# A change to a kernel

A Trainium2 kernel in raw Bass. Each change is traced through the code before it is run; then its result is given, and at the end why.

## The inputs

From the reference program:

~~~python
D_MODEL = 1024
BATCH = 1
SEQ = 128
DEPTH = 2
DEC_BATCH = 1
DEC_SEQ = 128
PAST_LEN = 128
GRID_W = 64
HEAD_DIM = 64
N_MOD = 6
RMS_EPS = 1e-6
N_ATTN_LAYERS = (DEPTH + 1) // 2
N_REC_LAYERS = DEPTH // 2
A_HEADS = D_MODEL // (2 * HEAD_DIM)
A_KV_HEADS = A_HEADS // 4
WINDOW = 128
ROPE_BASE = 10000.0
QBLK = 128
B_HEADS = D_MODEL // (2 * HEAD_DIM)
NA_ROWS = 8
NA_COLS = 16
C_DIM = D_MODEL // 2
C_SHORT = 3
C_EMB = 33
C_FFN = 64
HYENA_MIN_DECAY = math.log(1e-2) / 1.5
HYENA_MAX_DECAY = math.log(1e-2) / 0.3
D_KDIM = 128
D_VDIM = 128
D_HEADS = (D_MODEL // 2) // D_VDIM
D_CHUNK = 32
N_EXPERTS = 64
TOP_K = 8
D_EXPERT = 256
D_SHARED = 256
ROUTE_SCALE = 2.5
MOE_BLK = 128
A_Q = A_HEADS * HEAD_DIM
A_KV = A_KV_HEADS * HEAD_DIM
B_W = B_HEADS * HEAD_DIM
ATTN_SPLITS = (A_Q, A_KV, A_KV, B_W, B_W, B_W)
ATTN_IN = A_Q + 2 * A_KV + 3 * B_W
D_KTOT = D_HEADS * D_KDIM
D_VTOT = D_HEADS * D_VDIM
REC_SPLITS = (3 * C_DIM, D_KTOT, D_KTOT, D_KTOT, D_VTOT, D_VTOT)
~~~

The reference program's inputs, by name, type and shape:

~~~text
x_prompt: float32 [1, 128, 1024]
x_sample: float32 [1, 128, 1024]
cache_a_k: float32 [1, 1, 128, 2, 64]
cache_a_v: float32 [1, 1, 128, 2, 64]
cache_b_k: float32 [1, 1, 128, 8, 64]
cache_b_v: float32 [1, 1, 128, 8, 64]
state_d_fwd: float32 [1, 1, 4, 128, 128]
state_d_bwd: float32 [1, 1, 4, 128, 128]
c: float32 [1, 1024]
c_ctx: float32 [1024]
w_ada: float32 [2, 1024, 6144]
b_ada: float32 [2, 6144]
norm_mix: float32 [2, 1024]
norm_ffn: float32 [2, 1024]
w_in_attn: float32 [1, 1024, 2304]
w_out_attn: float32 [1, 1024, 1024]
sink_a: float32 [1, 8]
rpb_b: float32 [1, 8, 15, 31]
w_in_rec: float32 [1, 1024, 4096]
w_out_rec: float32 [1, 1024, 1024]
conv_w: float32 [1, 3, 1536]
conv_b: float32 [1, 1536]
filt_w1: float32 [1, 33, 64]
filt_b1: float32 [1, 64]
filt_w2: float32 [1, 64, 64]
filt_b2: float32 [1, 64]
filt_w3: float32 [1, 64, 64]
filt_b3: float32 [1, 64]
filt_freq: float32 [1, 64]
filt_w4: float32 [1, 64, 1024]
d_skip: float32 [1, 512]
lb_fwd: float32 [2, 512]
lb_bwd: float32 [2, 512]
norm_d: float32 [1, 128]
w_router: float32 [2, 1024, 64]
router_bias: float32 [2, 64]
w_gate: float32 [2, 64, 1024, 256]
w_up: float32 [2, 64, 1024, 256]
w_down: float32 [2, 64, 256, 1024]
ws_gate: float32 [2, 1024, 256]
ws_up: float32 [2, 1024, 256]
ws_down: float32 [2, 256, 1024]
final_norm: float32 [1024]
~~~

## The kernel

This version passes the check below. Parts that the changes do not touch are left out, as marked.

~~~python
from contextlib import ExitStack
import math
import numpy as np
import concourse.bass as bass
from concourse import mybir
F32 = mybir.dt.float32
BF16 = mybir.dt.bfloat16
I32 = mybir.dt.int32
U8 = mybir.dt.uint8
U32 = mybir.dt.uint32
ALU = mybir.AluOpType
ACT = mybir.ActivationFunctionType
AX = mybir.AxisListType.X
P = 128
D = 1024
KC = D // P
G = 2
# ... lines 18 to 27 left out
GRID_W, NA_COLS = 64, 16
NHD = 4
# ... lines 30 to 34 left out
BIG = 1e30
U = 4
STATIC, DOUBLE, QUAD = 2, 2, 24
CAP = {"T": 64, "D": 128, "Q": 32}
def plan():
# ... lines 40 to 42 left out
    for i, kind in enumerate("TQTTTTTTQTDQTDQTTTTTTQTTTTQ"):
# ... lines 44 to 48 left out
STEPS = plan()
NS = len(STEPS)
OWNER = [None] + [s for s, (_, _, m, _) in enumerate(STEPS) for _ in range(m)]
def constants():
# ... lines 53 to 57 left out
    def exponents(back):
        u, x = t[:, None], t[None, :]
        if back:
# ... lines 61 to 93 left out
    cs = np.clip(col - NA_COLS // 2, 0, GRID_W - NA_COLS)
    ok = (col[None, :] >= cs[:, None]) & (col[None, :] < cs[:, None] + NA_COLS)
    out["namask"] = np.where(ok, 0.0, -BIG)
    out["flip"] = (t[:, None] // GRID_W == t[None, :] // GRID_W) & (t[:, None] % GRID_W + t[None, :] % GRID_W == GRID_W - 1)
    out["ones"] = np.ones((P, P))
    out["slot"] = np.broadcast_to(np.arange(1, 2 * P + 1), (P, 2 * P))
# ... lines 100 to 110 left out
def trunk_kernel(nc, A, out, place):
# ... lines 112 to 158 left out
    with ctx:
        def sb(name, shape, dt=F32):
            return ctx.enter_context(nc.sbuf_tensor(name, shape, dt))
        def sem(name):
            return ctx.enter_context(nc.semaphore(name))
# ... lines 164 to 169 left out
        gates = sb("gates", [P, G, 2, D])
# ... lines 171 to 173 left out
        wk = big[:, 20480:32768]
# ... lines 175 to 187 left out
        back = sb("back", [P, G * P], BF16)
        sl = sb("sl", [P, 2])
        flagi = sb("flagi", [P, 1], I32)
        st = sb("st", [P, 32])
# ... lines 192 to 196 left out
        def cs(name, a=0, n=None):
            lo, hi = place[name]
            return cst[:, lo + a:(lo + a + n if n is not None else hi)]
        ident = cs("ident")
# ... lines 201 to 231 left out
        E = wk[:, 0:8192].rearrange("p (r h l t) -> p r h l t", r=2, h=NHD, l=8)
# ... lines 233 to 236 left out
        QK = hT[:, :, :].rearrange("p (b a h) t -> p b a (h t)", b=2, a=2)
        gu_slot = [big[:, k * 4096:(k + 1) * 4096].rearrange("p (a c f) -> p a c f", a=2, c=KC) for k in range(U)]
        d_slot = [big[:, 16384 + k * 2048:16384 + (k + 1) * 2048].rearrange("p (c n) -> p c n", c=2) for k in range(U)]
# ... lines 240 to 248 left out
        perm = wk[0:NE, 11840:11904]
        srt = wk[:, 11904:12160].rearrange("p (g a e) -> p g a e", g=G, a=2)
        eint = wk[:, 12160:12224].bitcast(I32)
        count = wk[:, 12224:12288]
        sT = wk[0:NE, 7424:7936].rearrange("p (g a t) -> p g a t", g=G, a=2)
        split = xn
        left = xn[:, 1, 0:G * NE].rearrange("p (g e) -> p g e", g=G)
        rem = xn[:, 0, :]
        lt = wk[:, 7168:7168 + G * P].rearrange("p (g t) -> p g t", g=G)
# ... lines 258 to 264 stand in the diff
        x_in = sem("x_in")
        small_in, gain_in = sem("small_in"), sem("gain_in")
        cvec_in = sem("cvec_in")
        brow_in, bkeep_in = sem("brow_in"), sem("bkeep_in")
        wt_in = [sem(f"wt_in{s}") for s in range(4)]
        wr_in = sem("wr_in")
        att_in = sem("att_in")
        conv_in = sem("conv_in")
        filt_in = sem("filt_in")
# ... lines 274 to 279 left out
        kv_out, st_out, y_out = sem("kv_out"), sem("st_out"), sem("y_out")
# ... lines 281 to 284 left out
        xn_ready, x_ready = sem("xn_ready"), sem("x_ready")
        xa_ready, half_ready = sem("xa_ready"), sem("half_ready")
        rot_ready, nab_ready = sem("rot_ready"), sem("nab_ready")
        negm_ready, exp_ready, o_ready = sem("negm_ready"), sem("exp_ready"), sem("o_ready")
        split_ready, tok_ready, mask_ready = sem("split_ready"), sem("tok_ready"), sem("mask_ready")
        sh_gu, sh_sg, sh_h, sh_y = (sem(f"sh_{k}") for k in ("gu", "sg", "h", "y"))
        oh_ready, rk_ready = sem("oh_ready"), sem("rk_ready")
        pos_done, key_ready, turned_done, sT_ready = sem("pos_done"), sem("key_ready"), sem("turned_done"), sem("sT_ready")
        perm_ready, srt_done, id_ready = sem("perm_ready"), sem("srt_done"), sem("id_ready")
        hga_filled, hga_ev, hgb_filled, hgb_ev = sem("hga_filled"), sem("hga_ev"), sem("hgb_filled"), sem("hgb_ev")
        gu_done, sg_ready, hid_step, h_ready = sem("gu_done"), sem("sg_ready"), sem("hid_step"), sem("h_ready")
# ... lines 296 to 302 stand in the diff
        hf_ready = sem("hf_ready")
        shf_free, z_ready, y_spec_ready = sem("shf_free"), sem("z_ready"), sem("y_spec_ready")
        lbd_ready, lb_ready, fs_ready, f_ready, lf_ready = (
            sem("lbd_ready"), sem("lb_ready"), sem("fs_ready"), sem("f_ready"), sem("lf_ready"))
        q_ready, sq_ready, sg_gate = sem("q_ready"), sem("sq_ready"), sem("sg_gate")
        k_ready, qk_ready, qc_ready, ko_ready = sem("k_ready"), sem("qk_ready"), sem("qc_ready"), sem("ko_ready")
        oss_ready, oms_ready, g_ready = sem("oss_ready"), sem("oms_ready"), sem("g_ready")
        def cols(w, n):
            v = w.rearrange("(p c) n -> p c n", c=KC)
# ... lines 312 to 318 left out
        T = {k: n for n, k in enumerate(sequence)}
# ... lines 320 to 332 left out
        def slot(n):
# ... lines 334 to 338 left out
        MB = [[banks[(J[f"tok{l}"] + 4 + i) % 8] for i in range(8)] for l in range(2)]
        ACC = [MB[l][3:7] for l in range(2)]
        GUB = [MB[l][0] for l in range(2)]
        TB = [MB[l][1] for l in range(2)]
        YB = [(MB[l][2], MB[l][7]) for l in range(2)]
        def after(eng, s, n):
            if not isinstance(n, int) or n > 0:
                eng.wait_ge(s, n)
# ... lines 347 to 357 left out
        def decayed(eng, lev, which, parts):
# ... lines 359 to 362 left out
            for src, r, k in parts:
                ins = eng.tensor_tensor(par(dst, k), par(glaT[:, src], k), par(E[:, r, :, lev - 1, :], k), ALU.mult)
            return ins
        block = ctx.enter_context(nc.Block())
        @block.sync
        def _(sp):
            sp.dma_start(cvec[:, 0, :], A["c_ctx"].rearrange("(p c) -> p c", c=KC)).then_inc(cvec_in, 16)
            sp.dma_start(cvec[:, 1, :], A["c"].rearrange("a (p c) -> (a p) c", c=KC)).then_inc(cvec_in, 16)
            def load_tiles(a, b, early=()):
                for n in range(a, b):
                    if BEFORE[n] is not None and BEFORE[n] not in early:
                        sp.wait_ge(mm_done, tile_job[BEFORE[n]] + 1)
                    sp.dma_start(slot(n), order[n]).then_inc(wt_in[SLOT[n]], 16)
                    if n == 0:
                        sp.dma_start(cst[:, 0:early_cst], A["cst"][:, 0:early_cst]).then_inc(cst0_in, 16)
                    if n == 1:
                        sp.dma_start(x[:, 0, :], A["x_prompt"][0]).then_inc(x_in, 16)
                        sp.dma_start(x[:, 1, :], A["x_sample"][0]).then_inc(x_in, 16)
                    if n == 4:
                        sp.dma_start(cst[:, early_cst:], A["cst"][:, early_cst:]).then_inc(cst_in, 16)
            def load_gate_up(k, wg, wu, s):
                for i, w in enumerate((wg, wu)):
                    sp.dma_start(gu_slot[k][:, i], w.rearrange("(p c) f -> p c f", c=KC)).then_inc(s, 16)
            def load_down(k, wd, s):
                sp.dma_start(d_slot[k], wd.rearrange("(p c) n -> p c n", c=2)).then_inc(s, 16)
            def of(w, l, e):
                return A[w][l, bass.ds(e, 1)].rearrange("a k n -> (a k) n") if not isinstance(e, int) else A[w][l, e]
            for l in range(2):
                load_tiles(T["in", 1, 3] if l else 0, T["out", l, 1] + 1)
                sp.wait_ge(mm_done, tile_job[T["out", l, 1]] + 1)
                sp.wait_ge(xa_ready, 3 * (l + 1))
                sp.wait_ge(kv_out, 64)
                load_gate_up(0, A["ws_gate"][l], A["ws_up"][l], gu_in[l][0])
                load_down(0, A["ws_down"][l], d_in[l][0])
                for s, (kind, r0, m, n0) in enumerate(STEPS):
                    if s == 1:
                        sp.wait_ge(id_ready, l + 1)
                    ids = [r if r < STATIC else sp.value_load(eint[0:1, r:r + 1], min_val=0, max_val=NE - 1) for r in range(r0, r0 + m)]
                    for q in range(m):
                        n = n0 + q
                        if n == U:
                            sp.wait_ge(sh_gu, l + 1)
                        elif n > U:
                            sp.wait_ge(gu_done, l * NS + OWNER[n - U] + 1)
                        load_gate_up(n % U, of("w_gate", l, ids[q]), of("w_up", l, ids[q]), gu_in[l][n % U])
                    for q in range(m):
                        n = n0 + q
                        if n == U:
                            sp.wait_ge(sh_y, l + 1)
                        elif n > U:
                            sp.wait_ge(y_filled, 2 * (l * NS + OWNER[n - U] + 1))
                        load_down(n % U, of("w_down", l, ids[q]), d_in[l][n % U])
                sp.wait_ge(flag_ready, l + 1)
                ov = OV[l]
                with sp.If(sp.value_load(flagi[0:1, 0:1], min_val=0, max_val=1) > 0):
                    sp.wait_ge(gu_done, (l + 1) * NS)
                    sp.wait_ge(y_filled, 2 * (l + 1) * NS)
                    with sp.Fori(0, NE) as e:
                        sp.wait_ge(ov["y"], 4 * e)
                        load_gate_up(0, of("w_gate", l, e), of("w_up", l, e), ov["in"])
                        load_down(0, of("w_down", l, e), ov["in"])
                    sp.wait_ge(ov["y"], 4 * NE)
# ... lines 425 to 431 stand in the diff
                return src.unsqueeze(0).to_broadcast([P, n])
            pool.memset(cT[:, :, :], 0.0).then_inc(c_ready, 1)
            pool.memset(bkeep, 0.0).then_inc(row_zero, 1)
            for i, (w, l) in enumerate([("norm_mix", 0), ("norm_mix", 1), ("norm_ffn", 0), ("norm_ffn", 1)]):
                pool.dma_start(gain[:, i, :], A[w][l].rearrange("(p c) -> p c", c=KC)).then_inc(gain_in, 16)
            for l in range(2):
                for i, v in enumerate((0, 1, 3, 4)):
                    pool.dma_start(bmod[:, l, i, :], A["b_ada"][l, v * D:(v + 1) * D].rearrange("(p c) -> p c", c=KC)).then_inc(gain_in, 16)
            pool.dma_start(fw1, A["filt_w1"][0]).then_inc(filt_in, 16)
            pool.dma_start(fw2, A["filt_w2"][0]).then_inc(filt_in, 16)
            pool.dma_start(fw3, A["filt_w3"][0]).then_inc(filt_in, 16)
            for i, w in enumerate(("filt_b1", "filt_b2", "filt_b3", "filt_freq")):
# ... lines 444 to 449 left out
            for i, v in enumerate((2, 5)):
# ... lines 451 to 459 left out
            for h in range(8):
                for r in range(2):
                    src = bass.AP(A["rpb_b"].tensor, (h * 15 + 7 - r) * 31 + 15 - (GRID_W - 1), [[1, GRID_W], [31, 2], [1, GRID_W]])
                    pool.dma_start(nab_in[64 * r:64 * r + 64, h, :].rearrange("p (a k) -> p a k", a=2), src).then_inc(att_in, 16)
            pool.dma_start(ck_a, A["cache_a_k"][0, 0].rearrange("t h d -> t (h d)")).then_inc(att_in, 16)
            pool.dma_start(cv_a, A["cache_a_v"][0, 0].rearrange("t h d -> t (h d)")).then_inc(att_in, 16)
            pool.dma_start(ck_b, A["cache_b_k"][0, 0].rearrange("t h d -> t (h d)")).then_inc(att_in, 16)
            pool.dma_start(cv_b, A["cache_b_v"][0, 0].rearrange("t h d -> t (h d)")).then_inc(att_in, 16)
            drained(pool, J["gate", 3, 0])
            pool.dma_start(brow, row(A["b_ada"][0, 5 * D:6 * D], D)).then_inc(brow_in, 16)
# ... lines 470 to 476 stand in the diff
            pool.dma_start(lb1[:, 0:512], row(A["lb_fwd"][1], 512)).then_inc(gla_in, 16)
            pool.dma_start(lb1[:, 512:1024], row(A["lb_bwd"][1], 512)).then_inc(gla_in, 16)
            for i in range(3):
                pool.dma_start(convw[:, i, :], row(A["conv_w"][0, i], 1536)).then_inc(conv_in, 16)
            pool.dma_start(convw[:, 3, :], row(A["conv_b"][0], 1536)).then_inc(conv_in, 16)
            n = 0
            for b in range(3):
                for g in range(G):
                    drained(pool, J["p1", b] + g)
# ... lines 486 to 492 left out
            for r, w in enumerate(("state_d_fwd", "state_d_bwd")):
# ... lines 494 to 498 left out
                    if lev in (1, 5):
                        drained(pool, J["E", g, 7 if lev == 1 else 15])
                    if lev >= 3:
                        pool.wait_ge(mm_done, J["S", g, lev - 2] + 1)
                    decayed(pool, lev, 1, ((1, 0, 0), (2, 1, 1))).then_inc(k_ready, 1)
            keys(0)
            for r, o in enumerate(("new_d_fwd", "new_d_bwd")):
                drained(pool, J["tailS"] + r)
                pool.dma_start(out[o][0, 0].rearrange("h k v -> k h v"),
# ... lines 508 to 518 stand in the diff
        @block.tensor
        def _(pe):
            def turn_group(j0, v, g):
                for half in range(2):
                    bk = fill(pe, j0 + half)
                    for i in range(4):
                        mm = pe.transpose(bk[:, i * P:(i + 1) * P], v[:, g, :].rearrange("p (k c) -> p c k", c=KC)[:, 4 * half + i, :], ident)
                    mm.then_inc(mm_done, 1)
            def transposes(stage, src, ready):
# ... lines 528 to 530 left out
            def project_out(l):
                drained(pe, J[f"oT{l}"] + 3)
                for k, (half, g) in enumerate(OUT):
                    if k == 3:
                        pe.wait_ge(xn_ready, 4 * l + 3)
# ... lines 536 to 538 left out
                    for c in range(KC):
                        mm = pe.matmul(bk[:, :], hT[:, c, g * P:(g + 1) * P], slot(T["out", l, half])[:, c, :],
                                       start=(c == 0), stop=(c == KC - 1))
                    mm.then_inc(mm_done, 1)
            def project_tile(j, n):
                tile_ready(pe, n)
                w = slot(n)
# ... lines 546 to 551 left out
            def ada_tile(i, l):
                bk = fill(pe, J["ada", i, l])
                tile_ready(pe, T["ada", l, i])
                w = slot(T["ada", l, i])
# ... lines 556 to 569 left out
            def ada_gate(i):
# ... lines 571 to 574 left out
                pe.matmul(bk[:, :], cs("spread", g * P, P), ab[v % 2][:, half * 512:half * 512 + 512],
                          start=True, stop=True).then_inc(mm_done, 1)
            def ada_keep(i):
# ... lines 578 to 580 left out
                for half in range(2):
                    r = 2 * ROWS * i + ROWS * half
                    mm = pe.matmul(bk[r:r + ROWS, :], cs("fold"), ab[v % 2][:, half * 512:half * 512 + 512], start=True, stop=True)
# ... lines 584 to 588 left out
            def bias_rows(i):
                pe.wait_ge(att_in, 16 * 20)
                pe.matmul(fill(pe, J["nab", i, 0])[:, :], cs("flip"), nab_in[:, 4 * i:4 * i + 4, :].rearrange("p h k -> p (h k)"),
                          start=True, stop=True).then_inc(mm_done, 1)
            def filter_job(kind, i):
                bk = fill(pe, J[kind, i, 0])
                if kind == "filt":
# ... lines 596 to 599 left out
                    a = cs("zemb")[0:33, :] if i == 0 else fact[:, 3, :]
# ... lines 601 to 604 left out
                else:
                    pe.wait_ge(hf_ready, 4)
                    m, of = ((0, 0), (2, 1), (3, 0))[i]
                    mm = pe.matmul(bk[:, :], cs("dft", m * P, P), hfil[:, of, :], start=True, stop=True)
                mm.then_inc(mm_done, 1)
            def before_attention():
# ... lines 611 to 616 left out
                transposes("hTmix0", xn, lambda g: pe.wait_ge(xn_ready, g + 1))
# ... lines 618 to 631 left out
            def attention():
                def tr(j, srcs):
                    bk = fill(pe, J["qkT"] + j)
                    for i, s in enumerate(srcs):
# ... lines 636 to 651 left out
                for kind, u in ATT:
# ... lines 653 to 665 left out
                    for i in range(n):
# ... lines 667 to 684 left out
                        else:
# ... lines 686 to 692 left out
                            for m, v in enumerate(vs):
# ... lines 694 to 697 left out
            def hyena_forward():
                for g in range(G):
                    pe.wait_ge(z_ready, g + 1)
                    for i in range(2):
                        pe.matmul(fill(pe, J["hyena"] + 2 * g + i)[:, :], cs("dft", i * P, P), proj[:, g, 512:1024],
                                  start=True, stop=True).then_inc(mm_done, 1)
            def hyena_inverse():
                for g in range(G):
                    pe.wait_ge(y_spec_ready, g + 1)
                    bk = fill(pe, J["hyenaI"] + g)
                    for i in range(2):
                        mm = pe.matmul(bk[:, :], cs("dft", (4 + i) * P, P), hyt[:, g, i, :], start=(i == 0), stop=(i == 1))
# ... lines 710 to 719 left out
            def gla(g):
# ... lines 721 to 724 left out
                for i, lo in enumerate((CQ, 0, 512)):
# ... lines 726 to 729 left out
                def decays(n):
# ... lines 731 to 733 left out
                    pe.matmul(bk[:, :], pr[:, lo:lo + P], cs("expo", r * 1024 + i * 512, 512),
# ... lines 735 to 767 left out
                if g == 0:
                    for r in range(2):
                        pe.matmul(fill(pe, J["tailE"] + r)[:, :], cs("tail", r * P, P), pr[:, CF + r * 512:CF + r * 512 + 512],
# ... lines 771 to 786 left out
            def route_sums(l):
                for g in range(G):
                    drained(pe, J["route", g, l])
                    bk = fill(pe, J[f"rsum{l}"] + g)
                    pe.matmul(bk[:, 0:NE], lt[:, g, :], cs("pair"), start=True, stop=True).then_inc(mm_done, 1)
# ... lines 792 to 798 left out
            def positions(l):
                pe.wait_ge(mask_ready, l + 1)
                bk = GUB[l]
                before, ones = cs("tail", P, P), cs("ones")
                pe.matmul(bk[:, 0:NE], before, sel[:, 0, :], start=True, stop=True)
                pe.matmul(bk[:, NE:2 * NE], ones, sel[:, 0, :], start=True, stop=False)
                pe.matmul(bk[:, NE:2 * NE], before, sel[:, 1, :], start=False, stop=True)
                pe.matmul(bk[:, 2 * NE:3 * NE], ones, sel[:, 0, :], start=True, stop=False)
                pe.matmul(bk[:, 2 * NE:3 * NE], ones, sel[:, 1, :], start=False, stop=True).then_inc(pos_done, 1)
            def key_columns(l):
                pe.wait_ge(key_ready, l + 1)
                pe.transpose(GUB[l][0:NE, 256:384], key, ident)
                for g in range(G):
                    for a in range(2):
                        mm = pe.transpose(ACC[l][0][0:NE, (2 * g + a) * P:(2 * g + a + 1) * P], sg[:, g, a, :], ident)
# ... lines 814 to 818 left out
                    for a in range(2):
                        mm = pe.matmul(GUB[l][:, (2 * g + a) * NE:(2 * g + a + 1) * NE], sT[:, g, a, :], perm, start=True, stop=True)
                mm.then_inc(srt_done, 1)
            def dense_half(w2, bk):
                for f in range(2):
                    for c in range(KC):
                        w = w2[:, c, :].rearrange("p (j f) -> p f j", f=2)[:, f, :]
                        mm = pe.matmul(bk[:, f * 256:(f + 1) * 256], w, hT[:, c, :], start=(c == 0), stop=(c == KC - 1))
                return mm
# ... lines 828 to 836 stand in the diff
                drained(pe, J[f"rsum{l}"] + 1)
                pe.wait_ge(gu_in[l][0], 32)
                dense_half(gu_slot[0][:, 0], MB[l][1])
                key_columns(l)
                dense_half(gu_slot[0][:, 1], MB[l][2]).then_inc(sh_gu, 1)
                into_ranks(l)
            def shared_down(l):
# ... lines 844 to 850 stand in the diff
                def gather(p, b, half):
                    if half == 0:
                        after(pe, oh_ready, base + p + 1)
                        after(pe, sl_ready, base + p - 1)
                    else:
                        after(pe, h_ready, base + p)
                    bk = (tb, gub)[half]
                    for i in range(4):
                        c = 4 * half + i
# ... lines 860 to 865 left out
                def gate_up(p, b):
                    kind, r0, m, n0 = STEPS[p]
                    after(pe, hga_ev, base + p + 1)
                    after(pe, hgb_ev, base + p + 1)
                    for q in range(m):
                        pe.wait_ge(gu_in[l][(n0 + q) % U], 32 * ((n0 + q) // U + 1))
                    for c in range(KC):
                        for q, r in enumerate(parts(m)):
                            mm = pe.matmul(gub[r, :], hg[:, b, c, r], gu_slot[(n0 + q) % U][:, :, c, :], start=(c == 0), stop=(c == KC - 1))
                    mm.then_inc(gu_done, 1)
                def turn(p, b, last):
                    kind, r0, m, n0 = STEPS[p]
                    after(pe, h_ready, base + p + 1)
                    if not last:
                        after(pe, hga_ev, base + p + 2)
# ... lines 881 to 886 left out
                def down(p):
                    kind, r0, m, n0 = STEPS[p]
                    after(pe, hsT_ready, base + p + 1)
                    for q in range(m):
                        pe.wait_ge(d_in[l][(n0 + q) % U], 16 * ((n0 + q) // U + 1))
                    for half in range(2):
                        for f in range(2):
                            for q, r in enumerate(parts(m)):
                                mm = pe.matmul(yb[half][r, :], hsT[:, f, r], d_slot[(n0 + q) % U][:, f, half * 512:(half + 1) * 512],
                                               start=(f == 0), stop=(f == 1))
                        mm.then_inc(y_filled, 1)
                def combine(p, last):
                    after(pe, ysp_ready, base + p + 1)
                    for g in range(G):
                        for half in range(2):
# ... lines 902 to 908 stand in the diff
                    if not last:
                        gather(p + 1, 1 - b, 0)
                    if p:
                        combine(p - 1, False)
                    else:
                        pe.wait_ge(rk_ready, l + 1)
                    turn(p, b, last)
                    if not last:
                        gather(p + 1, 1 - b, 1)
                    down(p)
                pe.wait_ge(tok_ready, 4 * l + 4)
                gather(0, 0, 0)
                gather(0, 0, 1)
                for p in range(NS):
                    step(p)
                combine(NS - 1, True)
# ... lines 925 to 931 stand in the diff
                        dense_half(gu_slot[0][:, 0], MB[l][0])
# ... lines 933 to 939 stand in the diff
                    attention()
                    ready = lambda g: drained(pe, AJ["v", NU - 1])
                else:
                    transposes("hTmix1", xn, lambda g: pe.wait_ge(xn_ready, 4 + g + 1))
                    kept_gates()
                    project_in1()
                    gla(0)
                    gla(1)
                    ready = lambda g: pe.wait_ge(o_ready, g + 1)
# ... lines 949 to 951 left out
                pe.wait_ge(xn_ready, 4 * l + 4)
# ... lines 953 to 958 left out
                shared_down(l)
                experts(l)
        @block.scalar
        def _(act):
            steps = [0]
            def link(ins):
                steps[0] += 1
                ins.then_inc(act_step, 1)
                act.wait_ge(act_step, steps[0])
# ... lines 968 to 978 stand in the diff
                if n in (2, 6):
                    act.wait_ge(mm_done, J[f"oT{n // 4}"] + 4)
                elif n in (4, 5):
                    act.wait_ge(mm_done, J["hB0"] + 2)
                act.activation(dst, x[:, g, :], ACT.Square, accum_out=st[:, 2 * g:2 * g + 1]).then_inc(ssq_ready, 1)
                root(n)
            def root(n):
                g = n % 2
                act.wait_ge(ms_ready, n + 1)
                act.activation(st[:, 2 * g + 1:2 * g + 2], st[:, 2 * g:2 * g + 1], ACT.Sqrt).then_inc(rt_ready, 1)
            def sumsq_half(l, half):
                act.wait_ge(xa_ready, 3 * l + 2 + half)
                c = slice(half * 512, half * 512 + 512)
                act.activation(xn[:, 1, c], x[:, 1, c], ACT.Square,
                               accum_out=(st[:, 14:15], st[:, 2:3])[half]).then_inc((half_ready, ssq_ready)[half], 1)
# ... lines 994 to 1037 left out
            def forget(i, r):
                for g in range(G):
# ... lines 1040 to 1042 left out
                    act.sem_inc(fs_ready, 1)
# ... lines 1044 to 1052 left out
            def gla(g):
# ... lines 1054 to 1070 left out
                act.activation(st[:, 8 + 4 * g:12 + 4 * g], st[:, 16 + 4 * g:20 + 4 * g], ACT.Sqrt).then_inc(oms_ready, 1)
# ... lines 1072 to 1088 left out
            def experts(l):
                base = l * NS
                gub, tb, yb = GUB[l], TB[l], YB[l]
                act.wait_ge(turned_done, l + 1)
                act.activation(sT.rearrange("p g a t -> p (g a t)"), ACC[l][0][0:NE, :], ACT.Copy).then_inc(sT_ready, 1)
                act.wait_ge(sh_gu, l + 1)
                dense_sigmoid(sh_sg, MB[l][1])
                def half_a(p, b):
                    after(act, hga_filled, base + p + 1)
                    act.activation(hg[:, b, 0:4, :], tb[:, :].rearrange("p (c t) -> p c t", c=4), ACT.Copy).then_inc(hga_ev, 1)
                def sig(p):
                    after(act, gu_done, base + p + 1)
                    act.activation(sgs, gub[:, 0:256], ACT.Sigmoid).then_inc(sg_ready, 1)
                def top_parts(p):
                    after(act, sl_ready, base + p + 1)
                    for half in range(2):
                        after(act, y_filled, 2 * (base + p) + half + 1)
                        act.activation(ysp[:, 0, half * 512:(half + 1) * 512], yb[half][:, :], ACT.Copy,
                                       scale=sl[:, 1:2]).then_inc(y1_ready, 1)
                    for half in range(2):
                        after(act, r_ready, 2 * (base + p) + half + 1)
                        act.activation(ysp[:, 1, half * 512:(half + 1) * 512], rem[:, half * 512:(half + 1) * 512],
                                       ACT.Copy).then_inc(y2_ready, 1)
                half_a(0, 0)
                for p in range(NS):
                    if p:
                        top_parts(p - 1)
                    sig(p)
# ... lines 1117 to 1122 stand in the diff
                    with act.Fori(0, NE) as e:
                        act.wait_ge(ov["gu"], e + 1)
                        dense_sigmoid(ov["sg"], MB[l][0])
            act.wait_ge(cvec_in, 32)
            act.activation(csg[:, :, :], cvec[:, :, :], ACT.Sigmoid).then_inc(c_sig, 1)
            for l in range(2):
                sumsq(4 * l)
                sumsq(4 * l + 1)
                for g in range(G):
# ... lines 1132 to 1169 left out
                act.activation(st[:, 15:16], cvec[:, 0, 0:1], ACT.Sigmoid)
# ... lines 1171 to 1178 left out
        def _(dve):
            steps = [0]
            def link(ins):
                steps[0] += 1
                ins.then_inc(dve_step, 1)
                dve.wait_ge(dve_step, steps[0])
            def norm(n):
                g = n % 2
                s = st[:, 2 * g:2 * g + 1]
                dve.wait_ge(ssq_ready, n + 1)
                if n in (3, 7):
                    dve.scalar_tensor_tensor(out=s, in0=s, scalar=1.0 / D, in1=st[:, 14:15], op0=ALU.mult, op1=ALU.add).then_inc(ms_ready, 1)
# ... lines 1191 to 1193 left out
                link(dve.reciprocal(st[:, 4 + g:5 + g], st[:, 2 * g + 1:2 * g + 2]))
                if n < 8:
                    dve.tensor_scalar(xn[:, g, :], x[:, g, :], st[:, 4 + g:5 + g], None, ALU.mult).then_inc(xn_ready, 1)
                else:
                    dve.wait_ge(fn_in, 16)
                    dve.scalar_tensor_tensor(out=fin[:, g, :], in0=x[:, g, :], scalar=st[:, 4 + g:5 + g], in1=fng,
                                             op0=ALU.mult, op1=ALU.mult).then_inc(xn_ready, 1)
            def to_hT(j, l, which, g):
                dve.wait_ge(mm_done, j + 1)
                bk = banks[j % 8]
                for i in range(4):
# ... lines 1205 to 1207 left out
                    ins = dve.tensor_scalar(hT[:, c, g * P:(g + 1) * P], bk[:, i * P:(i + 1) * P], mod[:, l, 2 * which + 1, c, g:g + 1],
                                            mod[:, l, 2 * which, c, g:g + 1], ALU.mult, ALU.add)
                ins.then_inc(ev_done, 1)
# ... lines 1211 to 1213 left out
            def ada_gate(i, l):
# ... lines 1215 to 1217 left out
                if l == 0:
                    dve.wait_ge(brow_in, 16 * (i // 4 + 1))
                    dve.tensor_tensor(gates[:, g, i // 4, c], bk[:, :], brow[:, c], ALU.add).then_inc(ev_done, 1)
                else:
                    dve.tensor_copy(gates[:, g, i // 4, c], bk[:, :]).then_inc(ev_done, 1)
            def ada_mod(i, l):
# ... lines 1224 to 1233 left out
                if i % 2:
# ... lines 1235 to 1237 left out
                    dve.sem_inc(mod_ready, 1)
# ... lines 1239 to 1281 left out
            def filter_taps(i):
# ... lines 1283 to 1286 left out
                dve.tensor_tensor(hfil[:, i, :], bk[:, :], cs("window"), ALU.mult).then_inc(ev_done, 1)
# ... lines 1288 to 1294 left out
            def bias_rows(i):
                bk = take(dve, J["nab", i, 0])
                dve.tensor_tensor(nab[:, 4 * i:4 * i + 4, :], bk[:, :].rearrange("p (h k) -> p h k", h=4),
                                  cs("namask").unsqueeze(1).to_broadcast([P, 4, P]), ALU.add).then_inc(ev_done, 1)
            def rope():
# ... lines 1300 to 1302 left out
                cos, sin = [cs("rope", a * 32, 32).rearrange("p (b c) -> p b c", b=2) for a in range(2)]
# ... lines 1304 to 1311 left out
                dve.sem_inc(rot_ready, 1)
# ... lines 1313 to 1365 left out
            def add_out(l):
                drained(dve, J["gate", 7, l])
                for k, (half, g) in enumerate(OUT):
# ... lines 1369 to 1372 left out
                    tmp = wk[:, k * 512:(k + 1) * 512]
                    dve.tensor_tensor(tmp, bk[:, :], gates[:, g, 0, c], ALU.mult).then_inc(ev_done, 1)
                    drained(dve, OJ[l][k])
                    ins = dve.tensor_tensor(x[:, g, c], x[:, g, c], tmp, ALU.add)
                    if k == 0:
                        link(ins)
                        continue
                    ins.then_inc(xa_ready, 1)
                    dve.wait_ge(xa_ready, 3 * l + k)
                    if k == 1:
                        norm(4 * l + 2)
                    if k == 2:
                        dve.wait_ge(half_ready, l + 1)
                        link(dve.tensor_scalar(st[:, 14:15], st[:, 14:15], 1.0 / D, EPS, ALU.mult, ALU.add))
                norm(4 * l + 3)
                to_hT(J[f"hB{l}"] + 1, l, 1, 1)
            def top8(l):
                drained(dve, J[f"rsum{l}"] + 1)
                sc, bi, best = rt[:, :, 0, :], rt[:, :, 1, :], st[:, 16:32].rearrange("p (g n) -> p g n", g=G)
                link(dve.tensor_tensor(bi, sc, rbias[:, l, :].unsqueeze(1).to_broadcast([P, G, NE]), ALU.add))
                for g in range(G):
                    ins = dve.max(out=best[:, g, :], in_=bi[:, g, :])
                link(ins)
                for g in range(G):
                    ins = dve.match_replace(out=sel[:, g, :], in_to_replace=best[:, g, :], in_values=bi[:, g, :], imm_value=-BIG)
                link(ins)
# ... lines 1399 to 1402 left out
                link(dve.tensor_reduce(st[:, 6:8], g0, AX, ALU.add))
                link(dve.reciprocal(st[:, 12:14], st[:, 6:8]))
                for g in range(G):
                    ins = dve.tensor_scalar(sg[:, g, 1, :], sg[:, g, 1, :], st[:, 12 + g:13 + g], 2.5, ALU.mult, ALU.mult)
                link(ins)
            def positions(l):
# ... lines 1409 to 1412 left out
                link(dve.scalar_tensor_tensor(out=key, in0=bk[:, 2 * NE:3 * NE], scalar=float(NE),
                                              in1=cs("slot", 0, NE), op0=ALU.mult, op1=ALU.subtract))
# ... lines 1415 to 1417 left out
            def rank_experts(l):
# ... lines 1419 to 1425 left out
                tmp = rest_of[:, 0, :]
# ... lines 1427 to 1429 left out
                link(dve.scalar_tensor_tensor(out=tmp, in0=count, scalar=float(NE), in1=ranked, op0=ALU.mult, op1=ALU.subtract))
                dve.tensor_scalar(eint, tmp, 1.0, None, ALU.subtract).then_inc(id_ready, 1)
            def rank_columns(l):
                dve.wait_ge(turned_done, l + 1)
                dve.tensor_scalar(perm, ranked[0:NE, :], GUB[l][0:NE, 256:257], None, ALU.is_equal).then_inc(perm_ready, 1)
# ... lines 1435 to 1437 left out
            def check_counts(l):
                over = rest_of[:, 1, :]
                link(dve.tensor_tensor(over, count, cs("caps"), ALU.is_gt))
                link(dve.max(out=st[:, 16:24], in_=over))
                dve.tensor_scalar(flagi[:, :], st[:, 16:17], 0.0, None, ALU.is_gt).then_inc(flag_ready, 1)
            def row_values(l):
                gate = srt[:, :, 1, :]
                link(dve.tensor_copy(rkg[:, :, :, 0], cs("tok").unsqueeze(2).to_broadcast([P, G, NE])))
# ... lines 1446 to 1468 left out
            def experts(l):
                base = l * NS
                gub, tb, yb, acc = GUB[l], TB[l], YB[l], ACC[l]
                def columns(p):
                    kind, r0, m, n0 = STEPS[p]
                    w = [P, G, m, CAP[kind]]
                    dve.tensor_tensor(onehot[:, p % 2].rearrange("p g (q s) -> p g q s", q=m),
                                      cs("slot", 0, CAP[kind]).unsqueeze(1).unsqueeze(1).to_broadcast(w),
                                      srt[:, :, 0, r0:r0 + m].unsqueeze(3).to_broadcast(w), ALU.is_equal).then_inc(oh_ready, 1)
                def half_b(p, b):
                    after(dve, hgb_filled, base + p + 1)
                    dve.tensor_copy(hg[:, b, 4:8, :], gub[:, :].rearrange("p (c t) -> p c t", c=4)).then_inc(hgb_ev, 1)
                def hidden(p):
                    after(dve, sg_ready, base + p + 1)
                    dve.tensor_tensor(sgs, sgs, gub[:, 0:256], ALU.mult).then_inc(hid_step, 1)
                    after(dve, hid_step, base + p + 1)
                    dve.tensor_tensor(hid.rearrange("p f j -> p j f"), sgs.rearrange("p (j f) -> p j f", f=2),
                                      gub[:, 256:512].rearrange("p (j f) -> p j f", f=2), ALU.mult).then_inc(h_ready, 1)
                def turned(p):
                    after(dve, t_done, base + p + 1)
                    dve.tensor_copy(hsT, tb[:, 0:256].rearrange("p (f t) -> p f t", f=2)).then_inc(hsT_ready, 1)
                    dve.tensor_copy(sl[:, 0:1], tb[:, 256:257])
                    m = STEPS[p][2]
                    for q in range(m):
                        r = slice(P // m * q, P // m * (q + 1))
                        a = 256 + 4 * q
# ... lines 1495 to 1506 stand in the diff
                        ins = dve.tensor_tensor(ysp[:, 2, h], rem[:, h], ysp[:, 1, h], ALU.subtract)
                    ins.then_inc(ysp_ready, 1)
                def step(p):
                    if p:
                        low_parts(p - 1)
                    hidden(p)
                    turned(p)
                    if p + 2 < NS:
                        columns(p + 2)
                    if p + 1 < NS:
                        half_b(p + 1, 1 - p % 2)
                dense_hidden(sh_sg, l + 1, sh_step, l + 1, sh_h, MB[l][1], MB[l][2])
                rows_in_ranks(l)
                columns(0)
                columns(1)
                half_b(0, 0)
                dve.wait_ge(sh_y, l + 1)
                row_values(l)
                check_counts(l)
# ... lines 1526 to 1549 stand in the diff
                    def then(ins):
                        nonlocal n
                        n += 1
                        ins.then_inc(ov["step"], 1)
                        dve.wait_ge(ov["step"], n)
                    then(dve.tensor_scalar(cap, key, ranked[:, NE - QUAD - 1:NE - QUAD], 32.0, ALU.is_ge, ALU.mult))
                    for last, op in ((STATIC + DOUBLE - 1, ALU.add), (STATIC - 1, ALU.subtract)):
                        then(dve.tensor_scalar(more, key, ranked[:, last:last + 1], 64.0, ALU.is_ge, ALU.mult))
                        then(dve.tensor_tensor(cap, cap, more, op))
                    then(dve.tensor_tensor(rest, sg[:, :, 0, :], cap.unsqueeze(1).to_broadcast([P, G, NE]), ALU.subtract))
                    then(dve.scalar_tensor_tensor(out=rest, in0=rest, scalar=32.0, in1=sg[:, :, 1, :], op0=ALU.is_gt, op1=ALU.mult))
                    with dve.Fori(0, NE) as e:
                        dense_hidden(ov["sg"], e + 1, ov["step"], 5 * e + n + 1, ov["h"], MB[l][0], MB[l][1])
                        for i in range(4):
                            g, half = i // 2, i % 2
# ... lines 1565 to 1571 stand in the diff
                            dve.wait_ge(ov["step"], 5 * e + n + 2 + i)
            def hyena():
                link(dve.memset(shf[:, :, :, :], 0.0))
                for s in range(2):
                    dve.sem_inc(shf_free, 1)
                dve.wait_ge(gla_in, 64)
                dve.tensor_tensor(lbt, lb1, lb0, ALU.subtract).then_inc(lbd_ready, 1)
                dve.wait_ge(conv_in, 64)
                n = 0
                for b in range(3):
                    for g in range(G):
# ... lines 1583 to 1590 left out
                        dve.sem_inc(shf_free, 1)
# ... lines 1592 to 1626 left out
            def silu_job(i, half, lo, s):
                for g in range(G):
                    dve.wait_ge(s, g + 1)
                    bk = take(dve, J["p1", i] + g)
                    ins = dve.tensor_tensor(proj[:, g, lo:lo + 512], bk[:, :], half[g], ALU.mult)
                    ins.then_inc(ev_done, 1)
                    drained(dve, J["p1", i] + g)
            def gla(g):
# ... lines 1635 to 1659 left out
                if g == 1:
                    dve.wait_ge(mm_done, J["S", 1, 7] + 1)
                    for r in range(2):
                        ins = dve.tensor_tensor(QK[:, 0, r, :].rearrange("p (h t) -> p h t", h=NHD), glaT[:, 0],
                                                E[:, r, :, 7, :], ALU.mult)
                        link(ins) if r == 0 else ins.then_inc(qc_ready, 1)
# ... lines 1666 to 1675 left out
                ms = st[:, 16 + 4 * g:20 + 4 * g]
# ... lines 1677 to 1679 left out
                rs = st[:, 8 + 4 * g:12 + 4 * g]
# ... lines 1681 to 1689 left out
            for l in range(2):
# ... lines 1691 to 1693 left out
                else:
# ... lines 1695 to 1701 left out
                    dve.sem_inc(q_ready, 1)
                    dve.sem_inc(q_ready, 1)
# ... lines 1704 to 1718 left out
_OUTS = [("y_prompt", (1, 128, 1024)), ("y_sample", (1, 128, 1024)), ("new_a_k", (1, 1, 128, 2, 64)),
# ... lines 1720 to 1739 left out
~~~

## The check

Each version is built for the chip and then run in the instruction-level simulator with its race detector on. The run must end, and the outputs must be finite and agree with the reference within bounds. A version can fail by a data race, a semaphore race, a deadlock, NaN or inf, wrong values, a read of memory that it has not written, or a refusal by the build. The simulator fills memory that was never written with NaN and refuses most reads of bytes that still belong to an earlier tile. The race detector takes semaphore waits and drains, with what follows from them, as order. Queue order serves between TensorE's matmuls and transposes, except in the row-tile case below; on another engine it does not order a compute instruction's write after an earlier compute instruction's read, whatever the distance. It also counts as data races, when nothing orders them, two engines on one PSUM bank and 32-partition quadrant, reads included; two matmuls from different row tiles of one tiling mode into one bank and quadrant; and two Pool instructions in which different Q7 cores both read or both write the same 16 partitions, the cores being counted from each operand's start partition. A wait on an engine's compute instruction covers its earlier compute instructions. Most reads of SBUF or PSUM bytes last written under another tensor's name are refused, padding included.

## Change 1, to the kernel above

~~~diff
--- before.py
+++ after.py
@@ -258,7 +258,7 @@
         hbd = wk[:, 9984:10496]
         sgd = wk[:, 10496:11008]
         fin = wk[:, 0:2048].rearrange("p (g n) -> p g n", g=G)
-        fng = wk[:, 2048:3072]
+        fng = gates[:, 0, 0, :]
         mm_done = sem("mm_done")
         ev_done = sem("ev_done")
         cst0_in, cst_in = sem("cst0_in"), sem("cst_in")
@@ -296,7 +296,7 @@
         t_done, hsT_ready, sl_ready = sem("t_done"), sem("hsT_ready"), sem("sl_ready")
         y_filled = sem("y_filled")
         y1_ready, r_ready, y2_ready, ysp_ready = sem("y1_ready"), sem("r_ready"), sem("y2_ready"), sem("ysp_ready")
-        c_done, acc_read = sem("c_done"), sem("acc_read")
+        c_done = sem("c_done")
         flag_ready, sh_step = sem("flag_ready"), sem("sh_step")
         OV = [{k: sem(f"over{l}_{k}") for k in ("in", "gu", "sg", "step", "h", "y", "add")} for l in range(2)]
         farg_ready = sem("farg_ready")
@@ -425,7 +425,10 @@
                 if l == 0:
                     sp.wait_ge(gu_done, (l + 1) * NS)
                     load_tiles(T["in", 1, 0], T["in", 1, 3], early=range(T["in", 1, 0]))
-                    sp.wait_ge(x_ready, 1)
+                    sp.wait_ge(x_ready, 2)
+            for g, o in enumerate(("y_prompt", "y_sample")):
+                sp.wait_ge(xn_ready, 9 + g)
+                sp.dma_start(out[o][0], fin[:, g, :]).then_inc(y_out, 16)
         @block.gpsimd
         def _(pool):
             def row(src, n):
@@ -470,7 +473,7 @@
             drained(pool, J["in", 4, 0] + 1)
             for o, lo, n in (("new_a_k", KA, 128), ("new_a_v", VA, 128), ("new_b_k", KB, 512), ("new_b_v", VB, 512)):
                 pool.dma_start(out[o][0, 0].rearrange("t h d -> t (h d)"), proj[:, 0, lo:lo + n]).then_inc(kv_out, 16)
-            pool.wait_ge(x_ready, 1)
+            pool.wait_ge(x_ready, 2)
             pool.dma_start(wr[:, :, :], A["w_router"][1].rearrange("(p c) e -> p c e", c=KC)).then_inc(wr_in, 16)
             pool.dma_start(lb0[:, 0:512], row(A["lb_fwd"][0], 512)).then_inc(gla_in, 16)
             pool.dma_start(lb0[:, 512:1024], row(A["lb_bwd"][0], 512)).then_inc(gla_in, 16)
@@ -508,11 +511,8 @@
                                QK[:, 0, r, :].rearrange("p (h v) -> p h v", h=NHD)).then_inc(st_out, 16)
             pool.wait_ge(st_out, 32)
             keys(1)
-            pool.wait_ge(x_ready, 2)
+            pool.wait_ge(xa_ready, 6)
             pool.dma_start(fng, row(A["final_norm"], D)).then_inc(fn_in, 16)
-            for g, o in enumerate(("y_prompt", "y_sample")):
-                pool.wait_ge(xn_ready, 9 + g)
-                pool.dma_start(out[o][0], fin[:, g, :]).then_inc(y_out, 16)
             pool.wait_ge(kv_out, 64)
             pool.wait_ge(st_out, 32)
             pool.wait_ge(y_out, 32)
@@ -828,9 +828,11 @@
             def dense_down(wd, outs, done, each):
                 for i in range(4):
                     g, half = i // 2, i % 2
+                    if each and i >= 2:
+                        each(i)
                     for f in range(2):
                         mm = pe.matmul(outs[i][:, :], hbd[:, f * 256 + g * P:f * 256 + (g + 1) * P],
-                                       wd[:, f, half * 512:(half + 1) * 512], start=(f == 0), stop=(each and f == 1))
+                                       wd[:, f, half * 512:(half + 1) * 512], start=(f == 0), stop=(each is not None and f == 1))
                     if each or i == 3:
                         mm.then_inc(done, 1)
             def shared_gate_up(l):
@@ -844,7 +846,7 @@
                 pe.wait_ge(sh_h, l + 1)
                 pe.wait_ge(d_in[l][0], 16)
                 drained(pe, J[f"tok{l}"] + 3)
-                dense_down(d_slot[0], ACC[l], sh_y, False)
+                dense_down(d_slot[0], ACC[l], sh_y, None)
             def experts(l):
                 base = l * NS
                 gub, tb, yb, acc = GUB[l], TB[l], YB[l], ACC[l]
@@ -902,7 +904,8 @@
                             for a in range(3):
                                 mm = pe.matmul(acc[2 * g + half][:, :], back[:, g * P:(g + 1) * P],
                                                ysp[:, a, half * 512:(half + 1) * 512], start=False, stop=(last and a == 2))
-                    mm.then_inc(c_done, 1)
+                            if last:
+                                mm.then_inc(c_done, 1)
                 def step(p):
                     b, last = p % 2, p == NS - 1
                     gate_up(p, b)
@@ -925,7 +928,6 @@
                 pe.wait_ge(flag_ready, l + 1)
                 ov = OV[l]
                 with pe.If(pe.value_load(flagi[0:1, 0:1], min_val=0, max_val=1) > 0):
-                    pe.wait_ge(acc_read, l + 1)
                     with pe.Fori(0, NE) as e:
                         pe.wait_ge(ov["in"], 48 * e + 48)
                         pe.wait_ge(ov["h"], e)
@@ -933,7 +935,7 @@
                         dense_half(gu_slot[0][:, 1], MB[l][1]).then_inc(ov["gu"], 1)
                         pe.wait_ge(ov["h"], e + 1)
                         pe.wait_ge(ov["add"], 4 * e)
-                        dense_down(d_slot[0], ACC[l], ov["y"], True)
+                        dense_down(d_slot[0], YB[l] + YB[l], ov["y"], lambda i: pe.wait_ge(ov["add"], 4 * e + i - 1))
             for l in range(2):
                 if l == 0:
                     before_attention()
@@ -968,11 +970,11 @@
             def sumsq(n):
                 g = n % 2
                 if n >= 8:
-                    act.wait_ge(x_ready, 2)
+                    act.wait_ge(x_ready, n - 5)
                 elif n in (2, 6):
                     act.wait_ge(xa_ready, 3 * (n // 4) + 1)
                 elif n >= 4:
-                    act.wait_ge(x_ready, n // 4)
+                    act.wait_ge(x_ready, n - 3)
                 else:
                     act.wait_ge(x_in, 32)
                 dst = fin[:, g, :] if n >= 8 else xn[:, g, :]
@@ -1117,6 +1119,7 @@
                     if p < NS - 1:
                         half_a(p + 1, 1 - p % 2)
                 top_parts(NS - 1)
+                act.activation(st[:, 15:16], cs("ones", 0, 1), ACT.Sqrt)
                 act.wait_ge(flag_ready, l + 1)
                 ov = OV[l]
                 with act.If(act.value_load(flagi[0:1, 0:1], min_val=0, max_val=1) > 0):
@@ -1495,12 +1498,13 @@
                         ins = dve.tensor_scalar(sl[r, 1:2], tb[r, a + 1:a + 2], tb[r, a + 2:a + 3], tb[r, a + 3:a + 4], ALU.add, ALU.add)
                     ins.then_inc(sl_ready, 1)
                 def low_parts(p):
+                    after(dve, sl_ready, base + p + 1)
+                    dve.tensor_scalar(back[:, :], cs("slot"), sl[:, 0:1], None, ALU.is_equal)
                     for half in range(2):
                         h = slice(half * 512, (half + 1) * 512)
                         after(dve, y1_ready, 2 * (base + p) + half + 1)
                         dve.scalar_tensor_tensor(out=rem[:, h], in0=yb[half][:, :], scalar=sl[:, 1:2], in1=ysp[:, 0, h],
                                                  op0=ALU.mult, op1=ALU.subtract).then_inc(r_ready, 1)
-                    dve.tensor_scalar(back[:, :], cs("slot"), sl[:, 0:1], None, ALU.is_equal)
                     for half in range(2):
                         h = slice(half * 512, (half + 1) * 512)
                         after(dve, y2_ready, 2 * (base + p) + half + 1)
@@ -1526,24 +1530,21 @@
                 for p in range(NS):
                     step(p)
                 low_parts(NS - 1)
-                dve.wait_ge(c_done, (l + 1) * NS)
+                overflow(l)
                 for g in range(G):
                     for half in range(2):
                         h = slice(half * 512, (half + 1) * 512)
                         tmp = xn[:, g, h]
-                        ins = dve.tensor_tensor(tmp, acc[2 * g + half][:, :], gates[:, g, 1, h], ALU.mult)
-                        if g == G - 1 and half:
-                            ins.then_inc(acc_read, 1)
-                            dve.wait_ge(acc_read, l + 1)
-                        else:
-                            link(ins)
-                        link(dve.tensor_tensor(x[:, g, h], x[:, g, h], tmp, ALU.add))
-                overflow(l)
-                dve.sem_inc(x_ready, 1)
+                        dve.wait_ge(c_done, 4 * l + 2 * g + half + 1)
+                        link(dve.tensor_tensor(tmp, acc[2 * g + half][:, :], gates[:, g, 1, h], ALU.mult))
+                        ins = dve.tensor_tensor(x[:, g, h], x[:, g, h], tmp, ALU.add)
+                        if half:
+                            ins.then_inc(x_ready, 1)
             def overflow(l):
                 ov = OV[l]
                 dve.wait_ge(flag_ready, l + 1)
                 with dve.If(dve.value_load(flagi[0:1, 0:1], min_val=0, max_val=1) > 0):
+                    dve.wait_ge(c_done, 4 * l + 4)
                     rest = xn[:, 0, 0:G * NE].rearrange("p (g e) -> p g e", g=G)
                     cap, more = xn[:, 0, 128:192], xn[:, 0, 192:256]
                     n = 0
@@ -1565,7 +1566,7 @@
                             h = slice(half * 512, (half + 1) * 512)
                             tmp = xn[:, 0, 512:1024]
                             dve.wait_ge(ov["y"], 4 * e + i + 1)
-                            dve.scalar_tensor_tensor(out=tmp, in0=ACC[l][i][:, :], scalar=rest[:, g, bass.ds(e, 1)],
+                            dve.scalar_tensor_tensor(out=tmp, in0=YB[l][i % 2][:, :], scalar=rest[:, g, bass.ds(e, 1)],
                                                      in1=gates[:, g, 1, h], op0=ALU.mult, op1=ALU.mult).then_inc(ov["add"], 1)
                             dve.wait_ge(ov["add"], 4 * e + i + 1)
                             dve.tensor_tensor(x[:, g, h], x[:, g, h], tmp, ALU.add).then_inc(ov["step"], 1)
~~~

### Trace

1. Hunks in order.
   - `fng` moves from `wk[:, 2048:3072]` to `gates[:, 0, 0, :]`.
   - `acc_read` is dropped, and `c_done` changes meaning.
   - SP waits `x_ready` 2 and takes over the two output DMAs.
   - Pool waits `x_ready` 2 before the router load, and loads `fng` after `xa_ready` 6.
   - `dense_down` takes a callable or None.
   - `combine` increments `c_done` once per accumulator bank, only in the last step.
   - The PE overflow drops its `acc_read` wait and writes the `YB` banks.
   - `sumsq` waits new `x_ready` counts.
   - ACT gains a Sqrt into `st[:, 15:16]`.
   - `low_parts` writes `back` first.
   - DVE runs `overflow` before the final add, which is now per bank, with two `x_ready` increments per layer.
   - The DVE overflow waits `c_done` and reads `YB`.

2. `fng` bytes. `gates[:, 0, 0, :]` is read in `add_out` by `dve.tensor_tensor(tmp, bk[:, :], gates[:, g, 0, c], ALU.mult)`. `xa_ready` rises at k = 1, 2, 3, so three per layer. The value 6 comes from layer 1, k = 3, and covers every earlier DVE read, all four k included. Later DVE reads use `gates[:, g, 1, h]`, which are other bytes. Shape [P, 1024] fp32 matches. The reader waits `fn_in` 16. The bytes are written and read under one tensor name. Closed by `pool.wait_ge(xa_ready, 6)`.

3. `x_ready` counts. DVE increments after half 1 of each g: values 1, 2 in layer 0 and 3, 4 in layer 1. `sumsq` waits `n - 3`: n=4 gives 1, n=5 gives 2. `n - 5`: n=8 gives 3, n=9 gives 4. SP and Pool wait 2, which is all of layer 0. The half 0 add of x carries no increment, but it precedes the half 1 add, and a wait on that covers it. Counts agree.

4. Does `sumsq` at the earlier count overwrite something live? At `x_ready` 1, ACT writes `xn[:, 0, :]`, while DVE may still be on g=1, touching `xn[:, 1, h]` and `x[:, 1, h]`. Readers of `rem` (same bytes as `xn[:, 0]`) are ACT itself, whose copies DVE waited through `y2_ready`, and DVE instructions that precede the increment. No overlap remains.

   At `x_ready` 3, ACT writes `fin[:, 0, :]`, that is wk 0:1024, big 20480:21504. PE may still be in the g=1 part of `combine(NS-1)`, reading `back` and `ysp`. The declaration of `ysp` is left out. However `d_slot[2]` is big 20480:22528 and `d_slot[3]` is 22528:24576, both live through the experts, so a `ysp` in wk 0:2048 would be destroyed by expert weights in the running kernel. The last reads of `d_slot[2]` are in `down`, which PE issues before `combine(NS-1)`. The chain `c_done` → DVE add → `x_ready` 3 covers them. The SP loads completed before those `down` matmuls by `d_in`. Nothing live is hit.

5. `c_done`. In the last combine, order g0h0, g0h1, g1h0, g1h1, each incrementing after its third matmul: layer 0 gives 1..4, layer 1 gives 5..8. DVE waits `4 * l + 2 * g + half + 1`: 1, 2, 3, 4 and 5..8. While DVE reads `acc[0]`, PE writes `acc[1]`, another of the `MB[l][3:7]` banks. No bank is shared at one time. The last printed use of the old count `(l + 1) * NS` is removed.

   The first `tmp` write goes to `xn[:, 0, 0:512]`, which DVE just read as `rem` when making `ysp[:, 2]`. Queue order does not settle that write after read. The wait does: `combine` starts with `after(pe, ysp_ready, base + p + 1)`, so `c_done` implies those reads finished.

6. `back` moved ahead of the `y1_ready` wait. Formerly `y1_ready` followed `y_filled`, hence PE's `combine(p-1)`. Is `back` now written while `combine(p-1)` still reads it? `low_parts(p)` follows `turned(p)` in DVE order, and `turned(p)` waits `t_done` base+p+1. In PE's `step(p)`, `combine(p - 1, False)` precedes `turn(p, b, last)`. So `t_done` of p covers the combine reads. For p=1: `combine(0)`, then `turn(1)`, then `back` for 1. For the last p the same order holds. At p=0 of layer 1 the previous reader is `combine(NS-1)` of layer 0, covered by `c_done` 4.

   `sl[:, 0:1]` is written before the instruction with `sl_ready`, and the new wait covers it. The next write of `sl`, in `turned(p+1)`, comes after `t_done` p+1, hence after `combine(p)`, hence after `ysp_ready` p, hence after the `back` instruction's read. `combine(p)` sees `back` through `ysp_ready`. Closed.

7. PE overflow without `acc_read`. PE writes MB 0, 1, 2, 7.
   - MB0: last readers ACT sigmoid and DVE hidden, covered by the `h_ready` wait in `turn`.
   - MB1: last readers are the `sl` instructions in `turned(NS-1)`, before `ysp_ready`.
   - MB2 and MB7: ACT `y1_ready` copies, which DVE waits on, and DVE's `rem` reads, again before `ysp_ready`.

   `combine(NS-1)` has waited `ysp_ready`, so all are ordered. ACC is no longer touched, so the DVE add may follow the overflow.

   Loop: e=0, i=0 writes MB2 and i=1 MB7 after `add` ≥ 0. i=2 waits `add` ≥ 1, the read of i=0. i=3 waits `add` ≥ 2. At e=1 `add` ≥ 4; at e=63, 252, then 253 and 254. DVE reads `YB[l][i % 2]` after `ov["y"]` 4e+i+1 and increments `add`. PE's increment for i=1 does not depend on DVE, and i=2 needs only DVE's i=0. No cycle. `YB` entries are tuples, so the sum has four elements. For the shared path `each=None` gives stop False and one increment at i=3, as `False` gave.

8. DVE overflow scratch. `rest`, `cap` and `more` lie in `xn[:, 0]`, formerly `rem`; `dve.wait_ge(c_done, 4 * l + 4)` precedes the first write and covers the `rem` reads. After the loop the add overwrites `xn[:, 0, h]`; `rest` was last read before `ov["add"]`, and `tmp` before the last `ov["step"]`, both waited. The sum into x only changes order, and x is ordered by that wait too.

9. Next layer's banks. Printed PE work after `experts(0)` is `transposes("hTmix1", ...)`, with `xn_ready` 5. DVE produces that in `norm(4)`, whose `ssq_ready` wait needs `sumsq(4)`, satisfied by `x_ready` 1. `norm(4)` comes after the whole add in DVE order, so every ACC read is past. The body of `transposes` is left out.

10. ACT's Sqrt. Input `cs("ones", 0, 1)` is [P, 1] of `cst`, loaded long before: PE used "ones" in `positions`, and ACT follows through `turned_done`. Value 1, finite. The printed users of `st[:, 15:16]` are this and a Sigmoid with no reader. Between the writes ACT waits on chains through its own later increments, so earlier ones are finished. Legal.

11. Output DMAs. SP leaves the l=1 pass, waits `xn_ready` 9 and 10 (norm 8 and 9), and stores `fin`. Pool still waits `y_out` 32. SP's last overflow wait depends on PE only, with DVE feeding it. SP is not needed by `norm(8)`, since Pool loads `fng`. No cycle.

12. Weighing: no printed line gives a fault. The riskiest new access is the early write of `back`, closed by `after(dve, t_done, base + p + 1)` in `turned`. Next is the early `fin` write, closed by the `d_slot[2]` overlap and `c_done`. Doubt remains in the left-out lines. The forecast is that the check would be passed.

Verdict before the run: it passes the check (chance of passing: 87 in 100).

### Result

The version passed the check.

## Why change 1 passed

A near version failed with a data race:

~~~text
RaceCondition: Single-core race (core 0)
READ(sl) without proper synchronization with prior op WRITE(sl) which is DVE instruction #291, but this READ is only synchronized with DVE instructions through #289.
Prior Instruction I-12287 : DVE TensorCopy out=[dt.float32@sl_set:[[2, 128], [1, 1]]] in=[dt.float32@bank4_set+256:[[512, 128], [1, 1]]] 
[cut]
~~~

From that version to this one:

~~~diff
--- before.py
+++ after.py
@@ -1499,4 +1499,5 @@
                     ins.then_inc(sl_ready, 1)
                 def low_parts(p):
+                    after(dve, sl_ready, base + p + 1)
                     dve.tensor_scalar(back[:, :], cs("slot"), sl[:, 0:1], None, ALU.is_equal)
                     for half in range(2):
~~~

The place that could most easily have broken is the `back` write that now opens `low_parts`. It reads `sl[:, 0:1]`, which `turned(p)` wrote on the same engine with `dve.tensor_copy(sl[:, 0:1], tb[:, 256:257])`. The line that keeps it right is `after(dve, sl_ready, base + p + 1)`: the last `sl` instruction of `turned(p)` raises `sl_ready`, and a wait on an engine's compute instruction covers its earlier compute instructions.

The near version lacks exactly that line. Its message names DVE instruction #291, a TensorCopy into `sl` from bank 4 at offset 256, which matches that copy, and says the read was synchronized only through #289. The reader's line is cut; it is likely the `back` instruction, since nothing else differs.

In the earlier kernel `back` stood after the `y1_ready` waits. ACT raises `y1_ready` in `top_parts` only after waiting on `sl_ready`, so the order followed through ACT.

The deciding rule is that, off TensorE, a same-engine read after a write needs a semaphore wait or an explicit drain. The message shows it, and the Trainium skill's VectorE page states that the DRAIN does not make such a read safe. That page also measured that one intervening DVE op removes the stale read, and other DVE ops stand between here, so harm on a chip from the near version is not shown (not run).

The trace in hindsight. Step 6 decided it: "`sl[:, 0:1]` is written before the instruction with `sl_ready`, and the new wait covers it." The near run confirms this. Its `t_done` argument for `back` against `combine(p-1)` also holds: `combine(p - 1, False)` precedes `turn(p, b, last)`.

Step 11 is false in "depends on PE only, with DVE feeding it": ACT also feeds that chain, through `dense_sigmoid(ov["sg"], MB[l][0])`. No cycle results.

Step 10 is false in "The printed users of `st[:, 15:16]` are this and a Sigmoid with no reader". For g = 1, `st[:, 8 + 4 * g:12 + 4 * g]` is `st[:, 12:16]`, which ACT's Sqrt in `gla` writes and DVE names as `rs`. Those uses lie in layer 1 between the two new Sqrt writes, and the run reported no race there.

Step 7 is too wide in "PE's increment for i=1 does not depend on DVE": `pe.wait_ge(ov["add"], 4 * e)` comes before it, and DVE raises `ov["add"]`. It holds only for DVE's reads of `YB` within the same pass e, which is enough to exclude the cycle.

The recounted values agree: `x_ready` 1 to 4, `c_done` 1 to 4 and 5 to 8, and `add` 252, 253, 254.

Step 4 inferred the place of `ysp`, whose declaration is left out. Step 9 relied on the left-out body of `transposes` and DVE's main loop, and step 10 on left-out ACT lines. The pass settles these doubts for the simulated run.

To carry over. When a VectorE instruction is moved ahead of a wait, check whether that wait also ordered, through another engine, an earlier write by VectorE itself that the instruction reads; if so, it needs another semaphore wait that covers that write, or an explicit drain, ahead of it.
